# Per-parity completion semaphores for the stores of the turned delta-net rows, with the matching waits on the sync and scalar queues

A Trainium2 kernel in raw Bass, reviewed for correctness before it was run.

## The reference

~~~python
import math
import jax, jax.numpy as jnp
from jax import lax
import numpy as np
D_MODEL = 1024
BATCH = 1
SEQ = 1024
DEPTH = 1
DEC_BATCH = 8
DEC_SEQ = 1
PAST_LEN = 1024
PAGE_SIZE = 128
DIL_GROUPS = ((128, 1), (512, 4), (2048, 16))
N_GROUPS = len(DIL_GROUPS)
HEADS_PER_GROUP = 4
ATT_HEADS = N_GROUPS * HEADS_PER_GROUP
ATT_HEAD_DIM = 64
ATT_WIDTH = ATT_HEADS * ATT_HEAD_DIM
ATT_OUT_WIDTH = HEADS_PER_GROUP * ATT_HEAD_DIM
ALIBI_EXP = 8.0
DN_HEADS = 4
DN_HEAD_DIM = 128
DN_WIDTH = DN_HEADS * DN_HEAD_DIM
DN_CONV = 4
DN_CHUNK = 64
DT_MIN = 1e-3
DT_MAX = 1e-1
D_FF = 2816
FFN_CONV = 3
DEEPNORM_ALPHA = (2 * DEPTH) ** 0.25
DEEPNORM_BETA = (8 * DEPTH) ** -0.25
LN_EPS = 1e-5
RMS_EPS = 1e-6
OFF_DN_QKV = 3 * ATT_WIDTH
OFF_DN_Z = OFF_DN_QKV + 3 * DN_WIDTH
OFF_DN_BETA = OFF_DN_Z + DN_WIDTH
OFF_DN_A = OFF_DN_BETA + DN_HEADS
OFF_GATE = OFF_DN_A + DN_HEADS
IN_WIDTH = OFF_GATE + 2 * D_MODEL
kernel_name = 'hybrid_dilated_attn_gated_deltanet_convffn_deepnorm_step'
def _layer_norm(x, g, b):
    xf = x.astype(jnp.float32)
    mu = jnp.mean(xf, axis=-1, keepdims=True)
    var = jnp.mean(jnp.square(xf - mu), axis=-1, keepdims=True)
    return ((xf - mu) * lax.rsqrt(var + LN_EPS) * g.astype(jnp.float32) + b.astype(jnp.float32)).astype(x.dtype)
def _l2norm(x):
    return x * lax.rsqrt(jnp.sum(jnp.square(x), axis=-1, keepdims=True) + RMS_EPS)
def _causal_dwconv(x, w, prev):
    width, t = w.shape[0], x.shape[1]
    xp = jnp.concatenate([prev.astype(x.dtype), x], axis=1)
    out = w[0] * xp[:, :t]
    for j in range(1, width):
        out = out + w[j] * xp[:, j:j + t]
    return out, xp[:, t:]
def _alibi_slopes():
    h = jnp.arange(1, ATT_HEADS + 1, dtype=jnp.float32)
    return jnp.exp2(-ALIBI_EXP * h / ATT_HEADS).reshape(N_GROUPS, HEADS_PER_GROUP)
def _dilated_prompt(q, k, v, window, dilation, slopes):
    b, t, h, e = q.shape
    steps = window // dilation
    n_sub = t // dilation
    n_blk = -(-n_sub // steps)
    pad = n_blk * steps - n_sub
    def to_blocks(a):
        a = a.reshape(b, n_sub, dilation, h, e).transpose(0, 2, 1, 3, 4)
        a = jnp.pad(a, ((0, 0), (0, 0), (0, pad), (0, 0), (0, 0)))
        return a.reshape(b, dilation, n_blk, steps, h, e)
    def with_prev(a):
        prev = jnp.pad(a[:, :, :-1], ((0, 0), (0, 0), (1, 0), (0, 0), (0, 0), (0, 0)))
        return jnp.concatenate([prev, a], axis=3)
    qb = to_blocks(q)
    kb = with_prev(to_blocks(k))
    vb = with_prev(to_blocks(v))
    s = jnp.einsum('brnqhe,brnkhe->brnhqk', qb, kb, preferred_element_type=jnp.float32) * (e ** -0.5)
    qi = jnp.arange(steps)[:, None]
    kj = jnp.arange(2 * steps)[None, :]
    dist = steps + qi - kj
    blk = jnp.arange(n_blk)[:, None, None]
    valid = (dist >= 0) & (dist <= steps) & ((blk > 0) | (kj >= steps))
    bias = -slopes[:, None, None] * (dilation * dist).astype(jnp.float32)
    s = jnp.where(valid[:, None], s + bias, -jnp.inf)
    m = jnp.max(s, axis=-1, keepdims=True)
    p = jnp.exp(s - m)
    l = jnp.sum(p, axis=-1, keepdims=True)
    o = jnp.einsum('brnhqk,brnkhe->brnqhe', (p / l).astype(v.dtype), vb, preferred_element_type=jnp.float32)
    lse = (m + jnp.log(l))[..., 0].transpose(0, 1, 2, 4, 3)
    def from_blocks(a):
        a = a.reshape(b, dilation, n_blk * steps, *a.shape[4:])[:, :, :n_sub]
        return jnp.swapaxes(a, 1, 2).reshape(b, t, *a.shape[3:])
    return from_blocks(o), from_blocks(lse)
def _dilated_step(q, k_ext, v_ext, n_past, window, dilation, slopes):
    b, s_new, h, e = q.shape
    steps = window // dilation
    back = jnp.arange(steps + 1)
    idx = n_past + jnp.arange(s_new)[:, None] - dilation * back[None, :]
    valid = idx >= 0
    idx = jnp.maximum(idx, 0)
    kg = jnp.take(k_ext, idx, axis=1)
    vg = jnp.take(v_ext, idx, axis=1)
    sc = jnp.einsum('bshe,bsihe->bshi', q, kg, preferred_element_type=jnp.float32) * (e ** -0.5)
    bias = -slopes[:, None] * (dilation * back).astype(jnp.float32)
    sc = jnp.where(valid[:, None, :], sc + bias, -jnp.inf)
    m = jnp.max(sc, axis=-1, keepdims=True)
    p = jnp.exp(sc - m)
    l = jnp.sum(p, axis=-1, keepdims=True)
    o = jnp.einsum('bshi,bsihe->bshe', (p / l).astype(v_ext.dtype), vg, preferred_element_type=jnp.float32)
    return o, (m + jnp.log(l))[..., 0]
def _combine_groups(outs, lses):
    w = jax.nn.softmax(jnp.stack(lses, axis=0), axis=0)
    return jnp.sum(w[..., None] * jnp.stack(outs, axis=0), axis=0)
def _delta_chunked(q, k, v, beta, g):
    b, t, h, dk = q.shape
    dv = v.shape[-1]
    c = DN_CHUNK
    nc = t // c
    def chunks(a):
        return a.reshape(b, nc, c, h, a.shape[-1]).transpose(1, 0, 3, 2, 4)
    qc, kc, vc = chunks(q), chunks(k), chunks(v)
    bc = chunks(beta[..., None])
    gcum = jnp.cumsum(chunks(g[..., None])[..., 0], axis=-1)
    tri = jnp.tril(jnp.ones((c, c), dtype=bool))
    tri_strict = jnp.tril(jnp.ones((c, c), dtype=bool), -1)
    decay = jnp.exp(jnp.where(tri, gcum[..., :, None] - gcum[..., None, :], -jnp.inf))
    kk = jnp.einsum('nbhid,nbhjd->nbhij', kc * bc, kc)
    lower = jnp.where(tri_strict, kk * decay, 0.0) + jnp.eye(c, dtype=jnp.float32)
    rhs = jnp.concatenate([vc * bc, kc * bc * jnp.exp(gcum)[..., None]], axis=-1)
    sol = lax.linalg.triangular_solve(lower, rhs, left_side=True, lower=True, unit_diagonal=True)
    u0, wk = sol[..., :dv], sol[..., dv:]
    attn = jnp.einsum('nbhid,nbhjd->nbhij', qc, kc) * decay
    q_dec = qc * jnp.exp(gcum)[..., None]
    k_dec = kc * jnp.exp(gcum[..., -1:] - gcum)[..., None]
    g_last = jnp.exp(gcum[..., -1])
    def step(s, xs):
        u0_, wk_, attn_, qd_, kd_, gl_ = xs
        u = u0_ - jnp.einsum('bhid,bhde->bhie', wk_, s)
        o = jnp.einsum('bhid,bhde->bhie', qd_, s) + jnp.einsum('bhij,bhje->bhie', attn_, u)
        s = s * gl_[..., None, None] + jnp.einsum('bhid,bhie->bhde', kd_, u)
        return s, o
    s0 = jnp.zeros((b, h, dk, dv), jnp.float32)
    s_fin, o = lax.scan(step, s0, (u0, wk, attn, q_dec, k_dec, g_last))
    return o.transpose(1, 0, 3, 2, 4).reshape(b, t, h, dv), s_fin
def _delta_recurrent(q, k, v, beta, g, s0):
    def step(s, xs):
        q_, k_, v_, b_, g_ = xs
        s = s * jnp.exp(g_)[..., None, None]
        u = b_[..., None] * (v_ - jnp.einsum('bhd,bhde->bhe', k_, s))
        s = s + jnp.einsum('bhd,bhe->bhde', k_, u)
        return s, jnp.einsum('bhd,bhde->bhe', q_, s)
    xs = (jnp.swapaxes(q, 0, 1), jnp.swapaxes(k, 0, 1), jnp.swapaxes(v, 0, 1),
          jnp.swapaxes(beta, 0, 1), jnp.swapaxes(g, 0, 1))
    s_fin, o = lax.scan(step, s0, xs)
    return jnp.swapaxes(o, 0, 1), s_fin
def _deltanet(qkv_pre, z, b_raw, a_raw, conv_prev, s_prev, w_conv, a_log, dt_bias, w_norm):
    bsz, t = qkv_pre.shape[:2]
    qkv, conv_new = _causal_dwconv(qkv_pre, w_conv, conv_prev)
    qkv = jax.nn.silu(qkv.astype(jnp.float32)).reshape(bsz, t, 3, DN_HEADS, DN_HEAD_DIM)
    q = _l2norm(qkv[:, :, 0]) * (DN_HEAD_DIM ** -0.5)
    k = _l2norm(qkv[:, :, 1])
    v = qkv[:, :, 2]
    beta = jax.nn.sigmoid(b_raw.astype(jnp.float32))
    g = -jnp.exp(a_log.astype(jnp.float32)) * jax.nn.softplus(a_raw.astype(jnp.float32) + dt_bias.astype(jnp.float32))
    if s_prev is None:
        o, s_new = _delta_chunked(q, k, v, beta, g)
    else:
        o, s_new = _delta_recurrent(q, k, v, beta, g, s_prev.astype(jnp.float32))
    zf = z.astype(jnp.float32).reshape(bsz, t, DN_HEADS, DN_HEAD_DIM)
    o = o * lax.rsqrt(jnp.mean(jnp.square(o), axis=-1, keepdims=True) + RMS_EPS) * w_norm.astype(jnp.float32) * jax.nn.silu(zf)
    return o.reshape(bsz, t, DN_WIDTH).astype(qkv_pre.dtype), conv_new, s_new.astype(qkv_pre.dtype)
def _conv_ffn(h, prev, w_up, w_conv, b_conv, w_down):
    up = h @ w_up
    a, gate = up[..., :D_FF], up[..., D_FF:]
    a_c, buf_new = _causal_dwconv(a, w_conv, prev)
    return (jax.nn.gelu(a_c + b_conv) * gate) @ w_down, buf_new
def _layer(x, kv_prev, dn_conv_prev, dn_s_prev, ffn_prev, lp):
    b, t, _ = x.shape
    prompt = kv_prev is None
    if prompt:
        dn_conv_prev = jnp.zeros((b, DN_CONV - 1, 3 * DN_WIDTH), x.dtype)
        ffn_prev = jnp.zeros((b, FFN_CONV - 1, D_FF), x.dtype)
    proj = x @ lp['w_in']
    qkv_a = proj[..., :OFF_DN_QKV].reshape(b, t, 3, N_GROUPS, HEADS_PER_GROUP, ATT_HEAD_DIM)
    slopes = _alibi_slopes()
    outs, lses, kv_new = [], [], []
    for gi, (window, dil) in enumerate(DIL_GROUPS):
        q, k, v = qkv_a[:, :, 0, gi], qkv_a[:, :, 1, gi], qkv_a[:, :, 2, gi]
        kv = jnp.stack([k, v], axis=2)
        if prompt:
            o, lse = _dilated_prompt(q, k, v, window, dil, slopes[gi])
            keep = min(window, t)
            kv_new.append(kv[:, t - keep:])
        else:
            n_past = kv_prev[gi].shape[1]
            kv_ext = jnp.concatenate([kv_prev[gi].astype(x.dtype), kv], axis=1)
            o, lse = _dilated_step(q, kv_ext[:, :, 0], kv_ext[:, :, 1], n_past, window, dil, slopes[gi])
            kv_new.append(kv_ext[:, -n_past:])
        outs.append(o)
        lses.append(lse)
    o_att = _combine_groups(outs, lses).reshape(b, t, ATT_OUT_WIDTH).astype(x.dtype)
    o_dn, dn_conv_new, dn_s_new = _deltanet(
        proj[..., OFF_DN_QKV:OFF_DN_Z], proj[..., OFF_DN_Z:OFF_DN_BETA],
        proj[..., OFF_DN_BETA:OFF_DN_A], proj[..., OFF_DN_A:OFF_GATE],
        dn_conv_prev, dn_s_prev, lp['w_dn_conv'], lp['dn_a_log'], lp['dn_dt_bias'], lp['dn_onorm_w'])
    gate = jax.nn.sigmoid(proj[..., OFF_GATE:].astype(jnp.float32))
    merged = gate[..., :D_MODEL] * (o_att @ lp['w_att_out']) + gate[..., D_MODEL:] * (o_dn @ lp['w_dn_out'])
    mix = merged.astype(x.dtype) @ lp['w_o']
    h = _layer_norm(DEEPNORM_ALPHA * x + mix, lp['ln1_g'], lp['ln1_b'])
    f, ffn_new = _conv_ffn(h, ffn_prev, lp['w_up'], lp['w_ffn_conv'], lp['b_ffn_conv'], lp['w_down'])
    y = _layer_norm(DEEPNORM_ALPHA * h + f, lp['ln2_g'], lp['ln2_b'])
    return y, (kv_new[0], kv_new[1], kv_new[2], dn_conv_new, dn_s_new, ffn_new)
def setup_inputs(seed: int = 0) -> dict:
    key = jax.random.key(seed)
    ks = jax.random.split(key, 24)
    f32 = jnp.float32
    def nrm(k, shape, scale):
        return jax.random.normal(k, shape, f32) * scale
    lw = [min(w, PAST_LEN) for w, _ in DIL_GROUPS]
    def kv_shape(n):
        return (DEPTH, DEC_BATCH, n, 2, HEADS_PER_GROUP, ATT_HEAD_DIM)
    dt = jnp.exp(jax.random.uniform(ks[11], (DEPTH, DN_HEADS), f32, math.log(DT_MIN), math.log(DT_MAX)))
    return {
        'x_prompt': nrm(ks[0], (BATCH, SEQ, D_MODEL), 1.0),
        'x_sample': nrm(ks[1], (DEC_BATCH, DEC_SEQ, D_MODEL), 1.0),
        'cache_kv_w128': nrm(ks[2], kv_shape(lw[0]), 1.0),
        'cache_kv_w512': nrm(ks[3], kv_shape(lw[1]), 1.0),
        'cache_kv_w2048': nrm(ks[4], kv_shape(lw[2]), 1.0),
        'state_dn_conv': nrm(ks[5], (DEPTH, DEC_BATCH, DN_CONV - 1, 3 * DN_WIDTH), 1.0),
        'state_dn_S': nrm(ks[6], (DEPTH, DEC_BATCH, DN_HEADS, DN_HEAD_DIM, DN_HEAD_DIM), 0.3),
        'state_ffn_conv': nrm(ks[7], (DEPTH, DEC_BATCH, FFN_CONV - 1, D_FF), 1.0),
        'w_in': nrm(ks[8], (DEPTH, D_MODEL, IN_WIDTH), D_MODEL ** -0.5),
        'w_dn_conv': nrm(ks[9], (DEPTH, DN_CONV, 3 * DN_WIDTH), DN_CONV ** -0.5),
        'dn_a_log': jnp.log(jax.random.uniform(ks[10], (DEPTH, DN_HEADS), f32, 1.0, 16.0)),
        'dn_dt_bias': dt + jnp.log(-jnp.expm1(-dt)),
        'dn_onorm_w': 1.0 + nrm(ks[12], (DEPTH, DN_HEAD_DIM), 0.02),
        'w_att_out': nrm(ks[13], (DEPTH, ATT_OUT_WIDTH, D_MODEL), ATT_OUT_WIDTH ** -0.5 * DEEPNORM_BETA),
        'w_dn_out': nrm(ks[14], (DEPTH, DN_WIDTH, D_MODEL), DN_WIDTH ** -0.5 * DEEPNORM_BETA),
        'w_o': nrm(ks[15], (DEPTH, D_MODEL, D_MODEL), D_MODEL ** -0.5 * DEEPNORM_BETA),
        'ln1_g': 1.0 + nrm(ks[16], (DEPTH, D_MODEL), 0.02),
        'ln1_b': nrm(ks[17], (DEPTH, D_MODEL), 0.02),
        'w_up': nrm(ks[18], (DEPTH, D_MODEL, 2 * D_FF), D_MODEL ** -0.5),
        'w_ffn_conv': nrm(ks[19], (DEPTH, FFN_CONV, D_FF), FFN_CONV ** -0.5),
        'b_ffn_conv': nrm(ks[20], (DEPTH, D_FF), 0.02),
        'w_down': nrm(ks[21], (DEPTH, D_FF, D_MODEL), D_FF ** -0.5 * DEEPNORM_BETA),
        'ln2_g': 1.0 + nrm(ks[22], (DEPTH, D_MODEL), 0.02),
        'ln2_b': nrm(ks[23], (DEPTH, D_MODEL), 0.02),
    }
def reference(x_prompt, x_sample, cache_kv_w128, cache_kv_w512, cache_kv_w2048, state_dn_conv,
              state_dn_S, state_ffn_conv, w_in, w_dn_conv, dn_a_log, dn_dt_bias, dn_onorm_w,
              w_att_out, w_dn_out, w_o, ln1_g, ln1_b, w_up, w_ffn_conv, b_ffn_conv, w_down,
              ln2_g, ln2_b):
    def layer_params(l):
        return {'w_in': w_in[l], 'w_dn_conv': w_dn_conv[l], 'dn_a_log': dn_a_log[l],
                'dn_dt_bias': dn_dt_bias[l], 'dn_onorm_w': dn_onorm_w[l], 'w_att_out': w_att_out[l],
                'w_dn_out': w_dn_out[l], 'w_o': w_o[l], 'ln1_g': ln1_g[l], 'ln1_b': ln1_b[l],
                'w_up': w_up[l], 'w_ffn_conv': w_ffn_conv[l], 'b_ffn_conv': b_ffn_conv[l],
                'w_down': w_down[l], 'ln2_g': ln2_g[l], 'ln2_b': ln2_b[l]}
    yp, ys = x_prompt, x_sample
    p_states, s_states = [], []
    for l in range(DEPTH):
        lp = layer_params(l)
        yp, st_p = _layer(yp, None, None, None, None, lp)
        p_states.append(st_p)
        ys, st_s = _layer(ys, (cache_kv_w128[l], cache_kv_w512[l], cache_kv_w2048[l]),
                          state_dn_conv[l], state_dn_S[l], state_ffn_conv[l], lp)
        s_states.append(st_s)
    def stacked(states, i):
        return jnp.stack([st[i] for st in states], axis=0)
    return (yp, ys,
            stacked(p_states, 0), stacked(p_states, 1), stacked(p_states, 2),
            stacked(p_states, 3), stacked(p_states, 4), stacked(p_states, 5),
            stacked(s_states, 0), stacked(s_states, 1), stacked(s_states, 2),
            stacked(s_states, 3), stacked(s_states, 4), stacked(s_states, 5))
_drawn_inputs = setup_inputs
def setup_inputs(seed=0):
    import zlib
    import numpy as np
    out = dict(_drawn_inputs(seed))
    spreads = {}
    factors = {'dn_onorm_w': 94.533,
     'ln1_g': 2.725,
     'ln1_b': 2.711,
     'b_ffn_conv': 8.0,
     'ln2_g': 22.248,
     'ln2_b': 22.95,
     'w_att_out': 3.276}
    for name, (base, spread) in spreads.items():
        noise = np.random.default_rng([zlib.crc32(name.encode()), seed]).standard_normal(out[name].shape)
        drawn = base * np.exp(spread * noise) if base else spread * noise
        out[name] = __import__('jax').numpy.asarray(drawn.astype(out[name].dtype))
    for name, factor in factors.items():
        out[name] = (out[name] * factor).astype(out[name].dtype)
    return out
~~~

## The kernel before

This version failed with a semaphore race:

~~~text
SemaphoreRace: SP (I-199) increments semaphore 214:turned_stored from 64 to 80 and is not ordered after Activation (I-16723)'s wait for it >= 64, which can be met by SP (I-159) (incremented it to 16), SP (I-160) (incremented it to 32), SP (I-161) (incremented it to 48), SP (I-162) (incremented it to 64) and also by SP (I-160) (incremented it to 32), SP (I-161) (incremented it to 48), SP (I-162) (incremented it to 64) and this update: on hardware the wait may pass after either.
~~~

Parts that the change does not touch are left out, as marked.

~~~python
import numpy as np
import concourse.bass as bass
from concourse import mybir
from contextlib import ExitStack
F32 = mybir.dt.float32
F32R = mybir.dt.float32r
ALU = mybir.AluOpType
ACT = mybir.ActivationFunctionType
AX = mybir.AxisListType
P = 128
D_MODEL, SEQ, SAMPLES = 1024, 1024, 8
D_FF = 2816
DIL = ((128, 1), (512, 4), (2048, 16))
GROUPS, HPG, HD = 3, 4, 64
ATT_W = GROUPS * HPG * HD
DN_H, DN_D = 4, 128
TOK = SEQ + SAMPLES
THIRDS = 3
TW = TOK // THIRDS
KT = D_MODEL // P
FT = D_FF // P
OFF_DN = 3 * ATT_W
OFF_Z = OFF_DN + 3 * DN_H * DN_D
OFF_BA = OFF_Z + DN_H * DN_D
OFF_GATE = OFF_BA + 2 * DN_H
ALPHA = 2.0 ** 0.25
LN_EPS, RMS_EPS = 1e-5, 1e-6
NEG = -1e30
N_CONSTS = 3
CONV_PARTS = ((0, 2 * TW, 2), (2 * TW, SEQ, 3))
CONV_STEPS = 4 * len(CONV_PARTS)
SAMPLE_STEPS = 7
FFN_STEPS = 12
SMALL_0, SMALL_S = 5, 19
BLOCKS = 8
TILES = SEQ // P
PAST = (128, 512, 1024)
SKEYS = (8, 8, 4)
SK = sum(SKEYS)
X_PIECES = ((0, 1), (1, 2), (2, 4), (4, 8))
U_BLK = 10
U_DN = 18
U_Z = U_DN + 12
U_GATE = U_Z + DN_H
U_BRANCH = U_GATE + 16
EARLY = 4
GATE_UNITS = 16
BESIDE_TILE = (2, 1, 1, 1, 1, 1, 1, 1, 1)
BESIDE_SAMPLES = GATE_UNITS - EARLY - sum(BESIDE_TILE)
U_MIX = U_BRANCH + KT
U_FFN = U_MIX + KT
PIECES = (8, 8, 6)
SPOTS, SPOT = 4, TW // 4
PAIRS = KT // 2
LAST_USED = 3 * (U_FFN - U_BRANCH + len(PIECES) * KT)
UNITS = U_FFN + sum(2 * n + KT for n in PIECES)
U_LAST = UNITS - KT
C_ID, C_DNW, C_FFW, C_FFB, C_G1, C_B1, C_G2, C_B2, C_INV, C_ON, C_R, C_FOLD, C_END = np.cumsum(
    [0, P, 12 * 4, FT * 3, FT, KT, KT, KT, KT, 1, 1, P, 8]).tolist()
HB = P // 2
QB = HB // 2
D_TRI, D_NEG, D_ONE, D_LEV, D_IDQ, D_END = np.cumsum([0, P, P, P, 5 * QB, QB]).tolist()
def third(j):
    return slice(j * TW, (j + 1) * TW)
def build(nc, I, O):
    ctx = ExitStack()
    with ctx:
        def sem(name):
            return ctx.enter_context(nc.semaphore(name))
        def held(stack, name, shape, dt=F32):
            return stack.enter_context(nc.sbuf_tensor(name, shape, dt))
        att_scr = nc.dram_tensor("att_scr", [GROUPS, SEQ, HPG * 66], F32).ap()
        dn_scr = nc.dram_tensor("dn_scr", [16, P, TOK], F32).ap()
        g_scr = nc.dram_tensor("g_scr", [TILES, DN_H * P], F32).ap()
        gate_scr = nc.dram_tensor("gate_scr", [16, P, TOK], F32).ap()
        tok_scr = nc.dram_tensor("tok_scr", [12, SEQ, P], F32).ap()
# ... lines 77 to 110 left out
        with middle:
# ... lines 112 to 119 left out
            ET = held(middle, "ET", [P, 4, P])
# ... lines 121 to 172 left out
            gl = held(late, "gl", [P, TOK])
            fstate = held(late, "fstate", [P, FT, SAMPLES, 2])
            ftails = held(late, "ftails", [P, FT, 10])
            fs_pad = held(late, "fs_pad", [P, 1])
            lst = held(late, "lst", [P, THIRDS, 12])
            inv = held(late, "inv", [P, P])
            mt = ab[:, 0:TW]
            total, power = cc, gl
        with ExitStack() as part:
            dwh = held(part, "dwh", [P, KT - 1, PIECES[-1] * P], F32R)
            dwl = held(part, "dwl", [P, KT - 1, PIECES[-1] * P], F32R)
            dws = held(part, "dws", [P, KT - 3, PIECES[-1] * P])
        U = ctx.enter_context(nc.psum_tensor("U", [P, 3, 512], F32))
        B34 = ctx.enter_context(nc.psum_tensor("B34", [P, 2, 512], F32))
        B56 = ctx.enter_context(nc.psum_tensor("B56", [P, 2, 512], F32))
        B7 = ctx.enter_context(nc.psum_tensor("B7", [P, 512], F32))
        consts_in, wba_in, wba_split = sem("consts_in"), sem("wba_in"), sem("wba_split")
        piece_in = [sem(f"piece_in{i}") for i in range(4)]
        x_in, state_in = piece_in, piece_in
        x_hi, x_lo = sem("x_hi"), sem("x_lo")
        zeroed = sem("zeroed")
        w_in = [sem("w_in0"), sem("w_in1")]
        w_hi, w_lo = sem("w_hi"), sem("w_lo")
        slice_done = sem("slice_done")
        taken = sem("taken")
        ba_rows, ba_staged = sem("ba_rows"), sem("ba_staged")
        ba_done, ba_raw, ba_act, ba_dve = sem("ba_done"), sem("ba_raw"), sem("ba_act"), sem("ba_dve")
        bias_in = sem("bias_in")
        qk_staged, v_staged = sem("qk_staged"), sem("v_staged")
        s_done, biased, maxed, exped = sem("s_done"), sem("biased"), sem("maxed"), sem("exped")
        pt_done, pt_taken = sem("pt_done"), sem("pt_taken")
        v_done, v_taken = sem("v_done"), sem("v_taken")
        pv_done, o_taken = sem("pv_done"), sem("o_taken")
        o_stored = [sem("o_stored0"), sem("o_stored1")]
        kv_stored = sem("kv_stored")
        conv_step, conv_tanh, conv_out, conv_stored, tail_stored = (
            sem("conv_step"), sem("conv_tanh"), sem("conv_out"), sem("conv_stored"), sem("tail_stored"))
        small_step = sem("small_step")
        sample_rows = sem("sample_rows")
        samp_in, samp_pe, samp_act, samp_dve = sem("samp_in"), sem("samp_pe"), sem("samp_act"), sem("samp_dve")
        dcst_in, dn_in, z_in, att_in = sem("dcst_in"), sem("dn_in"), sem("z_in"), sem("att_in")
        used = sem("used")
        gates_in = [sem("gates_in0"), sem("gates_in1")]
        merged, m_high, m_low, acc_in = sem("merged"), sem("m_high"), sem("m_low"), sem("acc_in")
        ln_sq, ln_sum, ln_stat, ln_var, ln_root, ln_mean, ln_wide, ln_cent, ln_aff, h_high, h_low, ln_step = (
            sem(n) for n in ("ln_sq", "ln_sum", "ln_stat", "ln_var", "ln_root", "ln_mean", "ln_wide", "ln_cent", "ln_aff",
                             "h_high", "h_low", "ln_step"))
        fstate_in, f_zero, a_taken, f_step, f_gelu, f_prod, f_high, f_low = (
            sem(n) for n in ("fstate_in", "f_zero", "a_taken", "f_step", "f_gelu", "f_prod", "f_high", "f_low"))
        y_stored, ftail_stored = sem("y_stored"), sem("ftail_stored")
        last_in = [sem(f"last_in{n}") for n in range(3)]
        ds_in, ds_pe, ds_act, ds_dve, ds_scaled, ds_prod, ds_new, ds_o = (
            sem(n) for n in ("ds_in", "ds_pe", "ds_act", "ds_dve", "ds_scaled", "ds_prod", "ds_new", "ds_o"))
        half_set = sem("half_set")
        values_in = sem("values_in")
        ss_ready, rs_ready = sem("ss_ready"), sem("rs_ready")
        cf_pe, cf_dve, cf_act = sem("cf_pe"), sem("cf_dve"), sem("cf_act")
        g_turned, g_stored, g_in = sem("g_turned"), sem("g_stored"), sem("g_in")
        decay_sum, decay_exp, decay_weighted = sem("decay_sum"), sem("decay_exp"), sem("decay_weighted")
        front_done = sem("front_done")
        squared, k_summed, k_rooted = sem("squared"), sem("k_summed"), sem("k_rooted")
        kd_ready, vp_ready, at_ready = sem("kd_ready"), sem("vp_ready"), sem("at_ready")
        rows_turned, turned_stored, kq_in, v_in = sem("rows_turned"), sem("turned_stored"), sem("kq_in"), sem("v_in")
        lb_ready, xt_ready, xt_diag = sem("lb_ready"), sem("xt_ready"), sem("xt_diag")
        x_done, x_taken, y_done, y_taken, z_done, x_added, zt_done = (
            sem("x_done"), sem("x_taken"), sem("y_done"), sem("y_taken"), sem("z_done"), sem("x_added"), sem("zt_done"))
        ks_done, r_ready, qs_taken, u_done, u_taken, od_done, o_ready, s_ready = (
            sem("ks_done"), sem("r_ready"), sem("qs_taken"), sem("u_done"), sem("u_taken"), sem("od_done"),
            sem("o_ready"), sem("s_ready"))
        o_squared, o_summed, o_rooted, on_ready, on_done, of_ready, of_high, of_low = (
            sem("o_squared"), sem("o_summed"), sem("o_rooted"), sem("on_ready"), sem("on_done"), sem("of_ready"),
            sem("of_high"), sem("of_low"))
        ae_ready, ae_exp, ao_ready, ao_done, ao_high, ao_low = (
            sem("ae_ready"), sem("ae_exp"), sem("ao_ready"), sem("ao_done"), sem("ao_high"), sem("ao_low"))
        gate_stored, dn_step, shifted, state_stored = (
            [sem("gate_stored0"), sem("gate_stored1")], sem("dn_step"), sem("shifted"), sem("state_stored"))
        GT = (0, 12, 6)
        S_FILLS = (5, 3, 21, 27, 4)
        ALL_QKV = 3 * U_DN
        def pairs(eng, first, count):
            with eng.Fori(0, count // 2) as i:
                for half in (0, 1):
                    yield i * 2 + (first + half), half, i
        def peeled(first, count):
            for n in range(first, first + count):
                yield n, n % 2, None
        def after(eng, s, n):
            if not (isinstance(n, int) and n <= 0):
                eng.wait_ge(s, n)
        def bulk(eng):
            yield from peeled(0, 2)
            yield from pairs(eng, 2, U_BLK - 2)
        class Steps:
            def __init__(self, eng, s):
                self.eng, self.s, self.base, self.n = eng, s, 0, 0
            def item(self, index, per):
                self.base, self.n, self.per = index * per, 0, per
            def link(self, ins):
                self.n += 1
                ins.then_inc(self.s, 1)
                self.eng.wait_ge(self.s, self.base + self.n)
        def blocks_of(eng, before_group=None):
            for b, par, _ in peeled(0, 2):
                yield b, par, 0, b, b > 0, "att"
            for b, par, i in pairs(eng, 2, 6):
                yield b, par, 0, b, True, "att"
            if before_group:
                before_group(1)
            for b, par, _ in peeled(BLOCKS, 2):
                yield b, par, 1, (0, par), par == 1, "dn"
            for b, par, i in pairs(eng, BLOCKS + 2, BLOCKS - 2):
                yield b, par, 1, (i + 1, par), par == 1, "dn"
            if before_group:
                before_group(2)
            for b, par, i in pairs(eng, 2 * BLOCKS, 4):
                yield b, par, 2, i * 2 + par, False, "dn"
            for b, par, _ in peeled(2 * BLOCKS + 4, 2):
                yield b, par, 2, b - 2 * BLOCKS, False, "z"
            for b, par, i in pairs(eng, 2 * BLOCKS + 6, 2):
                yield b, par, 2, i * 2 + (6 + par), False, "z"
        def cols(tiles, g, n):
            if g == 0:
                return tiles[:, :, bass.ds(n * P, P)]
            v = tiles.rearrange("p j (i d) -> p j d i", d=DIL[g][1])
            if g == 1:
# ... lines 298 to 307 left out
        LO, HI = slice(0, HB), slice(HB, P)
        QUARTER = [slice(n * QB, (n + 1) * QB) for n in range(4)]
# ... lines 310 to 313 left out
        QUARTERS = 18
        LEVELS = 6
# ... lines 316 to 334 left out
        FILLS = {1: (0, 0, 4, 1, (2, 0, 2, 0, 0, 2), 2), 2: (0, 0, 8, 2, (2, 1, 2, 1, 1, 3), 4)}
# ... lines 336 to 341 left out
        MIX_SLICE = 3 * U_MIX
        MIX_USED = 3 * (U_MIX - U_BRANCH)
        MIX_PAIRS = {17: ((0, 0), (0, 1)), 18: ((0, 2),), 19: ((0, 3),), 20: ((1, 0),), 21: ((1, 1),), 22: ((1, 2),)}
        MIX_AFFINE = {19: ((0, 0), (0, 1)), 20: ((0, 2), (0, 3)), 21: ((1, 0),), 22: ((1, 1),), 23: ((1, 2),)}
# ... lines 346 to 348 left out
            c = slice(f % 2 * KT * P, (f % 2 + 1) * KT * P)
            return tuple(h[:, f // 2 - 1].rearrange("p k t -> p (k t)")[:, c] for h in (hh, hl))
        def last_slices():
            for j in range(THIRDS):
                for f in range(KT):
                    yield j, f, j * KT + f
        LAST_PAIRS = {13: ((0, 0),), 14: ((0, 1),), 16: ((0, 2), (0, 3)), 19: ((1, 0),), 20: ((1, 1),), 21: ((1, 2),)}
        LAST_AFFINE = {14: ((0, 0),), 15: ((0, 1),), 17: ((0, 2), (0, 3)), 20: ((1, 0),), 21: ((1, 1),), 22: ((1, 2),)}
        LN_CENTRED = (PAIRS, THIRDS * PAIRS + PAIRS)
        LAST_SUMS = {5: (0, 1), 6: (2, 3), 7: (4, 5), 8: (6, 7), 15: (14, 15), 16: (), 22: (21, 22), 23: (23,)}
        SUMMED = {}
        for s in range(5, 3 * KT):
            for n in LAST_SUMS.get(s, (s - 1,)):
                SUMMED[n] = s
        def two(q):
            return slice(2 * q, 2 * q + 2)
        def ffn_tiles(eng, f0, n):
            if f0 == 0:
                yield from peeled(0, 2)
                yield from pairs(eng, 2, n - 2)
            else:
                yield from pairs(eng, 0, n)
        def opening(f0, p):
            return f0 == 0 and isinstance(p, int) and p == 0
        LN_BANKS = ((B34[:, 0, :], B34[:, 1, :]), (B56[:, 0, :], B56[:, 1, :]), (B34[:, 0, :], B34[:, 1, :]))
        OPEN_A, OPEN_B = (U[:, 0, 0:TW], U[:, 2, 0:TW], U[:, 0, 0:TW]), (U[:, 1, 0:TW], B7[:, 0:TW], U[:, 2, 0:TW])
        def pieces():
            f0, u0, before = 0, U_FFN, 3 * (U_FFN - U_BRANCH)
            for n in PIECES:
                yield n, f0, u0, before
                f0, u0, before = f0 + n, u0 + 2 * n + KT, before + 3 * KT
        block = ctx.enter_context(nc.Block())
        @block.sync
        def _(sp):
            sp.dma_start(stage[:, 0, :], I["wu"][0]).then_inc(w_in[0], 16)
            for i, (a, b) in enumerate(X_PIECES):
                sp.dma_start(xraw[:, a:b, :], I["xT"][:, a:b, :]).then_inc(x_in[i], 16)
            sp.dma_start(stage[:, 1, :], I["wu"][1]).then_inc(w_in[1], 16)
            def load(u, par):
                sp.wait_ge(w_lo, u - 1)
                sp.dma_start(stage[:, par, :], I["wu"][bass.ds(u, 1)].squeeze(0)).then_inc(w_in[par], 16)
            sp.dma_start(O["dnrows"], I["dnrows"][:, 1:3, :]).then_inc(shifted, 16)
            sp.dma_start(O["ffnrows"], I["ffnrows"][:, 1:2, :]).then_inc(shifted, 16)
            for u, par, _ in bulk(sp):
                load(u + 2, par)
            def next_bias(g):
                sp.wait_ge(biased, g * BLOCKS)
                sp.dma_start(bias[:], I["bias"][g]).then_inc(bias_in, 16)
                if g == 2:
                    sp.wait_ge(taken, ALL_QKV)
                    for grp in range(GROUPS):
                        keep = min(DIL[grp][0], SEQ)
                        sp.dma_start(O[f"kv{grp}"], qkv[:, GT[grp] + 2:GT[grp] + 6, SEQ - keep:TOK]).then_inc(
                            kv_stored, 16)
            def rows_out(f, n):
                sp.wait_ge(conv_out, f + 2)
                sp.dma_start(dn_scr[bass.ds(f, 1), :, 0:n].squeeze(0), thb[:, 0:n]).then_inc(conv_stored, 16)
            def turned_out(f, par):
                sp.wait_ge(rows_turned, f + 1)
                for q in range(4):
                    dst = tok_scr[bass.ds(f, 1)].squeeze(0).rearrange("(n t) (q e) -> q t n e", t=QB, e=QB)[q]
                    sp.dma_start(dst, pre[QUARTER[q], par, 3:3 + SEQ].rearrange("t (n e) -> t n e", e=QB)).then_inc(
                        turned_stored, 16)
            def cached(n, dst, sems):
                g, t = ((0, 0), (0, 1), (2, 0), (1, 0), (1, 1))[n]
                a = dst is vals
                src = I[f"cache{g}"].rearrange("b (c j d) e -> (b c) j d e", c=16, d=DIL[g][1])
                sp.dma_start(dst[:, n], src[:, 4 * t:4 * t + 4, 0, 256 * a:256 * a + 256]).then_inc(sems, 16)
            for b, par, g, n, prev, kind in blocks_of(sp, next_bias):
                load(b + (U_BLK + 2), par)
                if isinstance(b, int) and b in (2 * BLOCKS + 4, 2 * BLOCKS + 5):
                    sp.wait_ge(kv_stored, 48)
                    for m in ((0, 1) if b == 2 * BLOCKS + 4 else (2, 3, 4)):
                        cached(m, keys, samp_in)
                if kind != "att" and not (isinstance(b, int) and b == BLOCKS):
                    first_z = isinstance(b, int) and b == 2 * BLOCKS + 4
                    rows_out(b - (BLOCKS + 1), SEQ if kind == "dn" or first_z else TOK)
                    if kind == "dn" or first_z:
                        turned_out(b - (BLOCKS + 1), 1 - par)
                    if isinstance(b, int) and b == 2 * BLOCKS + 5:
                        sp.wait_ge(conv_step, 12 * CONV_STEPS + SAMPLE_STEPS)
                        sp.dma_start(O["dnconv"], tails[:]).then_inc(tail_stored, 16)
                        sp.wait_ge(sample_rows, 2)
                        sp.dma_start(dn_scr[0:12, :, SEQ:TOK].rearrange("f p b -> p f b"), sacc[:, 1]).then_inc(
                            tail_stored, 16)
                sp.wait_ge(o_taken, b + 1)
                src = obuf[:, par, :, :].rearrange("p h c -> p (h c)")
                if g == 0:
                    sp.dma_start(att_scr[0][bass.ds(b * P, P), :], src).then_inc(o_stored[par], 16)
                elif g == 1:
                    dst = att_scr[1].rearrange("(i d) c -> d i c", d=4)
                    sp.dma_start(dst[bass.ds(n[0], 1), par * P:(par + 1) * P, :].squeeze(0), src).then_inc(
                        o_stored[par], 16)
                else:
                    dst = att_scr[2].rearrange("(i d) c -> d i c", d=16)
                    for r in range(2):
                        sp.dma_start(dst[bass.ds(n * 2 + r, 1)].squeeze(0), src[64 * r:64 * r + 64, :]).then_inc(
                            o_stored[par], 16)
            rows_out(2 * BLOCKS - 1, TOK)
            sp.wait_ge(conv_stored, 16 * 16)
            sp.wait_ge(turned_stored, 64 * 12)
            sp.wait_ge(tail_stored, 32)
            for par in (0, 1):
                sp.wait_ge(o_stored[par], 16 * (4 + 4 + 8))
            sp.wait_ge(pv_done, 24)
            sp.wait_ge(conv_out, 17)
            sp.dma_start(dcst[:], I["dcst"]).then_inc(dcst_in, 16)
            sp.dma_start(sbias[:], I["sbias"]).then_inc(samp_in, 16)
            sp.dma_start(rt[:], I["rt"]).then_inc(samp_in, 16)
            def gate_out(u, par):
                sp.wait_ge(taken, (u + 1) * 3)
                sp.dma_start(gate_scr[bass.ds(u - U_GATE, 1)].squeeze(0), gth[:, par, :]).then_inc(gate_stored[par], 16)
            def qk_rows(t):
                sp.dma_start(dqk[:, t % 2], dn_scr[0:8, :, t * P:(t + 1) * P].rearrange("f p t -> p f t")).then_inc(
                    dn_in, 16)
            def kq_turned(t):
                sp.dma_start(qkt[:], tok_scr[0:8, t * P:(t + 1) * P, :].rearrange("f t e -> t f e")).then_inc(kq_in, 16)
            def v_turned(t):
                sp.dma_start(dv[:], tok_scr[8:12, t * P:(t + 1) * P, :].rearrange("f t e -> t f e")).then_inc(v_in, 16)
            def decays(t):
                sp.dma_start(ET[:].rearrange("p h q -> p (h q)"), g_scr[t:t + 1, :].to_broadcast([P, DN_H * P])).then_inc(
                    g_in, 16)
            load(U_GATE + 2, 0)
            for n in range(SK // 4):
                cached(n, vals, values_in)
            kq_turned(0)
            qk_rows(0)
            v_turned(0)
            sp.wait_ge(g_turned, 1)
            sp.dma_start(g_scr.rearrange("t (h q) -> (t h) q", h=DN_H), gT[:]).then_inc(g_stored, 16)
            sp.wait_ge(g_stored, 16)
            decays(0)
            for x in range(EARLY - 1):
                load(U_GATE + 3 + x, (x + 1) % 2)
                gate_out(U_GATE + x, x % 2)
            gate_out(U_GATE + EARLY - 1, (EARLY - 1) % 2)
            for i, u, units in tiles():
                load(u + 2, u % 2)
                if i < TILES:
                    if i > 0:
                        sp.wait_ge(ao_low, i + 1)
                    sp.dma_start(abuf[:].rearrange("p g h c -> p g (h c)"),
                                 att_scr[:, i * P:(i + 1) * P, :].rearrange("g t c -> t g c")).then_inc(att_in, 16)
                if i > 0:
                    after(sp, of_ready, i - 1)
                    sp.dma_start(zin[:], dn_scr[12:16, :, (i - 1) * P:i * P].rearrange("f p t -> p f t")).then_inc(z_in, 16)
                if i + 1 < TILES:
                    sp.wait_ge(decay_weighted, i + 1)
                    decays(i + 1)
                    after(sp, ks_done, i)
                    qk_rows(i + 1)
                    sp.wait_ge(kd_ready, i + 1)
                    kq_turned(i + 1)
                for x in range(1, units):
                    gate_out(u + x - 1, (u + x - 1) % 2)
                    load(u + x + 2, (u + x) % 2)
                if i + 1 < TILES:
                    sp.wait_ge(vp_ready, i + 1)
                    v_turned(i + 1)
                gate_out(u + units - 1, (u + units - 1) % 2)
            sp.wait_ge(s_ready, TILES + 1)
            sp.dma_start(O["pS"], S[:]).then_inc(state_stored, 16)
            def gates_of(f, par):
# ... lines 512 to 1113 left out
                after(pe, used, before + s - 2)
                pe.wait_ge(w_lo, U_LAST + f + 1)
                ks = range(PIECES[-1])
                whf, wlf = (wh[:, 0], wl[:, 0]) if f == 0 else (dwh[:, f - 1], dwl[:, f - 1])
                for k in ks:
                    if s == 0 and k == ks[-1]:
                        pe.wait_ge(f_low, FT)
                    c = slice(k * P, (k + 1) * P)
                    if k == 2 and s in (10, 13, 17, 19):
                        {10: ln_stats, 13: ln_spread, 17: ln_stats, 19: ln_spread}[s](1, s // 16)
                    for m, (a, b) in enumerate(((whf, xh), (wlf, xh), (whf, xl))):
                        ins = nc.tensor.matmul(U[:, s % 3, 0:TW], a[:, c], b[:, k, third(j)], start=k == 0 and m == 0,
                                               stop=k == ks[-1] and m == 2)
                ins.then_inc(slice_done, 1)
            ln_stats(1, 2)
            ln_spread(1, 2)
        @block.scalar
        def _(act):
            act.dma_start(wba[:], I["wba"]).then_inc(wba_in, 16)
            act.dma_start(cst[:], I["cst"]).then_inc(consts_in, 16)
            act.dma_start(sconv[:], I["sconv"]).then_inc(consts_in, 16)
            act.dma_start(bac[:], I["bac"].to_broadcast([P, 2, DN_H])).then_inc(consts_in, 16)
            def high(u, par):
                act.wait_ge(w_in[par], (u - par) * 8 + 16)
                after(act, slice_done, u * 3 - 3)
                nc.scalar.activation(wh[:, par, :], stage[:, par, :], ACT.Copy).then_inc(w_hi, 1)
            def take(u, j, dst):
                act.wait_ge(slice_done, u * 3 + (j + 1))
                nc.scalar.activation(dst, U[:, j, 0:TW], ACT.Copy).then_inc(taken, 1)
            high(0, 0)
            for i, (a, b) in enumerate(X_PIECES):
                act.wait_ge(x_in[i], 16)
                for k in range(a, b):
                    nc.scalar.activation(xh[:, k, :], xraw[:, k, :], ACT.Copy).then_inc(x_hi, 1)
                if i == 0:
                    act.wait_ge(wba_in, 16)
                    nc.scalar.activation(wbr[:, :, 0:8], wba[:], ACT.Copy).then_inc(wba_split, 1)
            act.dma_start(bias[:], I["bias"][0]).then_inc(bias_in, 16)
            act.wait_ge(x_lo, KT)
            for u, par, _ in bulk(act):
                high(u + 1, 1 - par)
                for j in range(THIRDS):
                    take(u, j, qkv[:, bass.ds(u, 1), third(j)].squeeze(1))
            act.wait_ge(ba_raw, 1)
            act.wait_ge(ba_dve, 1)
            nc.scalar.activation(babuf[:, 2], babuf[:, 0], ACT.Tanh, scale=0.5).then_inc(ba_act, 1)
            nc.scalar.activation(babuf[:, 4], babuf[:, 3], ACT.Exp, scale=-1.0).then_inc(ba_act, 1)
            nc.scalar.activation(bac[:, 0, :], bac[:, 0, :], ACT.Exp).then_inc(ba_act, 1)
            act.wait_ge(ba_dve, 2)
            nc.scalar.activation(babuf[:, 5], babuf[:, 4], ACT.Ln).then_inc(ba_act, 1)
            act.wait_ge(zeroed, 1)
            for b, par, g, n, prev, kind in blocks_of(act):
                u = b + U_BLK
                parts = 2 if prev else 1
                high(u + 1, 1 - par)
                def take_part(j):
                    if kind == "att":
                        take(u, j, qkv[:, bass.ds(u, 1), third(j)].squeeze(1))
                        return
                    if j == 0:
                        act.wait_ge(conv_out, b - BLOCKS)
                        if kind == "dn" or isinstance(b, int) and b < 2 * BLOCKS + 6:
                            after(act, turned_stored, (b - (BLOCKS + 1)) * 64)
                    take(u, j, pre[:, par, 3 + j * TW:3 + (j + 1) * TW])
                take_part(0)
                act.wait_ge(v_done, b + 1)
                after(act, pv_done, b)
                nc.scalar.activation(vtok[:, par, :], B7[:, 0:256], ACT.Copy).then_inc(v_taken, 1)
                act.wait_ge(maxed, b + 1)
                after(act, pt_done, b)
                after(act, o_stored[par], stored_before(b, par, g, n))
                for slot in range(HPG):
                    h = (slot % 2) * 2 + slot // 2
                    ins = nc.scalar.activation(pb[:, slot, 0:parts, :], sb[:, slot, 0:parts, :], ACT.Exp,
                                               bias=nmax[:, slot:slot + 1], accum_out=obuf[:, par, h, 64:65])
                ins.then_inc(exped, 1)
                take_part(1)
                act.wait_ge(pt_done, b + 1)
                after(act, pv_done, b)
                if parts == 2:
                    src, dst = B56[:, :, :], pts[:].rearrange("p (a c) k -> p a (c k)", a=2)
                else:
                    src = B56[:].rearrange("p a (c t k) -> p a c t k", t=2, k=P)[:, :, :, 0, :]
                    dst = pts[:].rearrange("p (a c t) k -> p a c t k", a=2, t=2)[:, :, :, 0, :]
                nc.scalar.activation(dst, src, ACT.Copy).then_inc(pt_taken, 1)
                take_part(2)
                if kind != "att":
                    f = b - BLOCKS
                    after(act, conv_stored, f * 16)
                if kind == "dn":
                    act.wait_ge(conv_step, f * CONV_STEPS + CONV_STEPS)
                    nc.scalar.activation(thb[:, 0:SEQ], cb[:, 0:SEQ], ACT.Tanh, scale=0.5).then_inc(conv_tanh, 1)
                elif kind == "z":
                    act.wait_ge(taken, u * 3 + 3)
                    nc.scalar.activation(thb[:], pre[:, par, 3:3 + TOK], ACT.Tanh, scale=0.5).then_inc(conv_tanh, 1)
                    if isinstance(b, int) and b == 2 * BLOCKS + 4:
                        act.wait_ge(conv_step, 12 * CONV_STEPS + SAMPLE_STEPS)
                        nc.scalar.activation(sacc[:, 1], sacc[:, 0], ACT.Tanh, scale=0.5).then_inc(sample_rows, 1)
            def start_unit(u, par):
                high(u + 1, 1 - par)
            def quarter(u, par, j, c):
                if c == 5:
                    act.wait_ge(slice_done, u * 3 + (j + 1))
                    if j == 0:
                        after(act, gate_stored[par], (u - (U_GATE + par)) * 8)
                    nc.scalar.activation(gth[:, par, third(j)], U[:, j, 0:TW], ACT.Tanh, scale=0.5).then_inc(taken, 1)
            beside = Beside(U_GATE, 0, EARLY, quarter, start_unit)
            act.wait_ge(samp_pe, 1)
            act.wait_ge(pv_done, 24)
            act.wait_ge(kv_stored, 48)
            flat = sq[:].rearrange("b g k e -> b (g k e)")
            nc.scalar.activation(flat[:, 0:1024], B34[0:SAMPLES, :, :], ACT.Copy)
            nc.scalar.activation(flat[:, 1024:2048], B56[0:SAMPLES, :, :], ACT.Copy)
            nc.scalar.activation(flat[:, 2048:2304], B7[0:SAMPLES, 0:256], ACT.Copy).then_inc(samp_act, 1)
            act.wait_ge(samp_act, 1)
            nc.scalar.activation(sq[:, :, 0, :], sq[:, :, 0, :], ACT.Copy, scale=HD ** -0.5).then_inc(samp_act, 1)
            beside.run(S_FILLS[0])
            act.wait_ge(samp_pe, 2)
            nc.scalar.activation(qb[:, 0:2, :], B34[:, 0, :], ACT.Copy)
            nc.scalar.activation(qb[:, 2, :], B34[:, 1, 0:256], ACT.Copy).then_inc(samp_act, 1)
            beside.run(S_FILLS[1])
            act.wait_ge(cf_pe, 1)
            nc.scalar.activation(gT[:], B56[0:DN_H * TILES, 0, 0:P], ACT.Copy).then_inc(g_turned, 1)
            nc.scalar.activation(cf[:, 1, 0:32], B7[:, 0:32], ACT.Exp)
            nc.scalar.activation(cf[:, 2, 0:32], B7[:, 32:64], ACT.Exp).then_inc(cf_act, 1)
# ... lines 1239 to 1253 left out
            def squares(t):
                act.wait_ge(kq_in, 16 * t + 16)
                nc.scalar.activation(sqk[:], qkt[:, 4:8, :], ACT.Square, scale=0.5).then_inc(squared, 1)
                nc.scalar.activation(qkt[:, 0:4, :], qkt[:, 0:4, :], ACT.Square, scale=0.5).then_inc(squared, 1)
# ... lines 1258 to 1283 left out
            def value_sides(t):
                act.wait_ge(k_rooted, t + 1)
                act.wait_ge(v_in, 16 * t + 16)
                for h in range(DN_H):
                    ins = nc.scalar.activation(vp[:, t % 2, h, :], dv[:, h, :], ACT.Identity, bias=0.0,
# ... lines 1289 to 1463 left out
        def _(dve):
# ... lines 1465 to 1504 left out
            def silu(b, par, kind):
                dve.wait_ge(conv_tanh, b - (BLOCKS - 1))
                n, src = (SEQ, cb[:, 0:SEQ]) if kind == "dn" else (TOK, pre[:, par, 3:3 + TOK])
                nc.vector.scalar_tensor_tensor(thb[:, 0:n], thb[:, 0:n], 1.0, src, ALU.add, ALU.mult).then_inc(conv_out, 1)
# ... lines 1509 to 1516 left out
            for b, par, g, n, prev, kind in blocks_of(dve):
# ... lines 1518 to 1537 left out
                nc.vector.tensor_reduce(nmax[:], sb[:, :, 0:parts, :], AX.XY, ALU.max, negate=True).then_inc(maxed, 1)
                if kind != "att" and not (isinstance(b, int) and b == BLOCKS):
                    first_z = isinstance(b, int) and b == 2 * BLOCKS + 4
                    silu(b - 1, 1 - par, "dn" if kind == "dn" or first_z else "z")
                    if kind == "dn" or first_z:
                        dve.wait_ge(conv_out, b - (BLOCKS - 1))
                        nc.vector.transpose(pre[:, 1 - par, 3:3 + SEQ], thb[:, 0:SEQ]).then_inc(rows_turned, 1)
                if kind == "dn":
                    f = b - BLOCKS
                    cv.item(f, CONV_STEPS)
                    dnw = [cst[:, bass.ds(f * 4 + (C_DNW + i), 1)] for i in range(4)]
# ... lines 1549 to 1555 left out
                    nc.vector.tensor_scalar(tails[:, bass.ds(f, 1), :].squeeze(1), pre[:, par, SEQ:SEQ + 11], 1.0, None,
                                            ALU.mult)
                if isinstance(b, int) and b == 2 * BLOCKS + 4:
                    sample_conv()
                if isinstance(b, int) and b == 2 * BLOCKS + 5:
                    dve.wait_ge(sample_rows, 1)
                    nc.vector.scalar_tensor_tensor(sacc[:, 1], sacc[:, 1], 1.0, sacc[:, 0], ALU.add, ALU.mult).then_inc(
# ... lines 1563 to 1568 left out
                nc.vector.tensor_scalar(obuf[:, par, :, 0:64], B7[:, 256:512].rearrange("p (h e) -> p h e", e=64),
                                        1.0, None, ALU.mult).then_inc(o_taken, 1)
            silu(2 * BLOCKS + 7, 1, "z")
            def mark(ins):
                ins.then_inc(samp_dve, 1)
# ... lines 1574 to 1586 left out
            CACHED = ((0, 2), (2, 1), (3, 2))
# ... lines 1588 to 2068 left out
OUTS = {"kv0": (P, 4, 136), "kv1": (P, 4, 520), "kv2": (P, 4, TOK), "dnconv": (P, 12, 11), "shift0": (SAMPLES, 127, 512),
# ... lines 2070 to 2087 left out
def kernel(**inputs):
# ... lines 2089 to 2092 left out
    ins = {name[3:]: nc.dram_tensor(name, a.shape, mybir.dt.from_np(a.dtype), kind="ExternalInput").ap()
           for name, a in arrays.items()}
    outs = {name: nc.dram_tensor("out_" + name, shape, F32, kind="ExternalOutput").ap() for name, shape in OUTS.items()}
# ... lines 2096 to 2100 left out
~~~

## The change

The convolved q, k and v rows are turned in 32×32 blocks into the spare half of `pre` and stored to `tok_scr` by four DMAs per row tile. The scalar engine must not refill that half of `pre` until its four stores have landed. The single counter let increments for the next tile, in the other half, meet a wait meant for this one. Giving each half of `pre` its own semaphore, and scaling the waits to 64 per use of that half, makes each wait attributable to one set of stores.

~~~diff
--- before.py
+++ after.py
@@ -231,9 +231,10 @@
         decay_sum, decay_exp, decay_weighted = sem("decay_sum"), sem("decay_exp"), sem("decay_weighted")
         front_done = sem("front_done")
         squared, k_summed, k_rooted = sem("squared"), sem("k_summed"), sem("k_rooted")
         kd_ready, vp_ready, at_ready = sem("kd_ready"), sem("vp_ready"), sem("at_ready")
-        rows_turned, turned_stored, kq_in, v_in = sem("rows_turned"), sem("turned_stored"), sem("kq_in"), sem("v_in")
+        rows_turned, kq_in, v_in = sem("rows_turned"), sem("kq_in"), sem("v_in")
+        turned_stored = [sem("turned_stored0"), sem("turned_stored1")]
         lb_ready, xt_ready, xt_diag = sem("lb_ready"), sem("xt_ready"), sem("xt_diag")
         x_done, x_taken, y_done, y_taken, z_done, x_added, zt_done = (
             sem("x_done"), sem("x_taken"), sem("y_done"), sem("y_taken"), sem("z_done"), sem("x_added"), sem("zt_done"))
         ks_done, r_ready, qs_taken, u_done, u_taken, od_done, o_ready, s_ready = (
@@ -407,9 +408,9 @@
                 sp.wait_ge(rows_turned, f + 1)
                 for q in range(4):
                     dst = tok_scr[bass.ds(f, 1)].squeeze(0).rearrange("(n t) (q e) -> q t n e", t=QB, e=QB)[q]
                     sp.dma_start(dst, pre[QUARTER[q], par, 3:3 + SEQ].rearrange("t (n e) -> t n e", e=QB)).then_inc(
-                        turned_stored, 16)
+                        turned_stored[par], 16)
             def cached(n, dst, sems):
                 g, t = ((0, 0), (0, 1), (2, 0), (1, 0), (1, 1))[n]
                 a = dst is vals
                 src = I[f"cache{g}"].rearrange("b (c j d) e -> (b c) j d e", c=16, d=DIL[g][1])
@@ -445,9 +446,10 @@
                         sp.dma_start(dst[bass.ds(n * 2 + r, 1)].squeeze(0), src[64 * r:64 * r + 64, :]).then_inc(
                             o_stored[par], 16)
             rows_out(2 * BLOCKS - 1, TOK)
             sp.wait_ge(conv_stored, 16 * 16)
-            sp.wait_ge(turned_stored, 64 * 12)
+            for par in (0, 1):
+                sp.wait_ge(turned_stored[par], 64 * 6)
             sp.wait_ge(tail_stored, 32)
             for par in (0, 1):
                 sp.wait_ge(o_stored[par], 16 * (4 + 4 + 8))
             sp.wait_ge(pv_done, 24)
@@ -1172,9 +1174,9 @@
                         return
                     if j == 0:
                         act.wait_ge(conv_out, b - BLOCKS)
                         if kind == "dn" or isinstance(b, int) and b < 2 * BLOCKS + 6:
-                            after(act, turned_stored, (b - (BLOCKS + 1)) * 64)
+                            after(act, turned_stored[par], (b - (BLOCKS + par)) * 32)
                     take(u, j, pre[:, par, 3 + j * TW:3 + (j + 1) * TW])
                 take_part(0)
                 act.wait_ge(v_done, b + 1)
                 after(act, pv_done, b)
~~~

## The check

The check is the build for the chip, then a run in the instruction-level simulator with its race detector on. The run must end, and the outputs must be finite and agree with the reference within bounds. The ways it can end:

A. it passes
B. a data race: two accesses to the same memory (SBUF, PSUM or DRAM) that nothing orders, a PSUM bank conflict among them
C. a semaphore race: a wait that different increments can meet, or an increment or clear that is not ordered with a wait and can change what the wait sees
D. deadlock or hang: instructions wait on each other for ever, whether the build finds the cycle, the simulator stops, or the run times out
E. NaN or inf turns up in an output or on the way
F. wrong values: finite, but they differ from the reference by more than the check allows
G. a read of memory that was never written or still holds another tile's data, or an access out of bounds
H. the build refuses the kernel: no space, an operand or instruction that the hardware rules do not allow, or a check of the builder such as low-precision accumulation
I. the chip stops the program with an error

## The review, before the run

**Counts on the new semaphores.** `turned_out(f, par)` runs for blocks 9 to 20, so f is 0..11, and even f goes to parity 0. Each call adds 4 × 16 = 64, so each semaphore ends at 384, which equals `64 * 6`.

ACT waits for `(b - (BLOCKS + par)) * 32`:
- Blocks 8 and 9 give 0 and are skipped.
- Block 10 gives 64 on parity 0 (f = 0), and block 11 gives 64 on parity 1 (f = 1).
- Block 16 gives 256 (f = 0, 2, 4, 6).
- Blocks 20 and 21 give 384, covering f = 10 and f = 11.

Each value covers exactly the previous user of that half of `pre`. In the loops the expression reduces to a multiple of the loop variable plus a constant, as before.

**The semaphore race.** The next increment on one parity is for f+2. It waits for `rows_turned`, which follows `silu`, which follows the tanh of tile f+2. ACT issues that tanh after its wait for tile f. The chain is closed, so the reported race is gone. The Trainium skill's DMA page supports one semaphore per in-flight slot.

**Deadlock.** The f = 11 store is issued in SP's block 20, and ACT needs it in block 21. The set of stores awaited is no stricter than before.

**Layout.** `pre[32q+t, 3+32n+e]` holds feature 32q+e of token 32n+t. The `(n t) (q e) -> q t n e` destination puts it in the right place. SP waits for both parities before it reads `tok_scr`.

**Semaphore supply.** `turned_stored` was number 214. By count, the last one moves from 253 to 254, below 256, with little room.

**Readers of `thb`: the place that deserves the least trust.** `thb` is a single buffer. Tile f has two readers after `silu`: the `rows_out` DMA, and the DVE `nc.vector.transpose(pre[:, 1 - par, 3:3 + SEQ], thb[:, 0:SEQ])`. ACT overwrites `thb` with the next tanh.

For a "dn" block ACT waits for `conv_stored`, then for `conv_step` at `f * CONV_STEPS + CONV_STEPS`. DVE takes the conv steps of tile f after the transpose of tile f-1, so both readers are covered.

For block 20, the first "z" block, there is no such `conv_step` wait before the tanh. ACT executes `after(act, conv_stored, f * 16)` with f = 12 (192), then `act.wait_ge(taken, u * 3 + 3)` on its own counter, then writes `thb[:]`. The 192nd count comes from `rows_out(11)`, which waits only for `conv_out` ≥ 13, the increment of `silu(19)`. The transpose of f = 11 is issued after that `silu` and signals only `rows_turned`.

SP waits for `rows_turned` in `turned_out(11)`, after `rows_out(11)` was already issued. ACT learns of it through `turned_stored[1]` ≥ 384, but only in block 21.

ACT's other waits in block 20 do not help:
- `maxed` ≥ 21 precedes `silu(19)` in DVE order.
- `o_stored` and `w_in` come from earlier SP blocks.
- `pt_done` and `slice_done` come from PE; nothing shown makes PE wait on DVE work after this transpose.
- The wait for `12 * CONV_STEPS + SAMPLE_STEPS` follows the tanh.

So the DVE read of `thb` for f = 11 and the ACT write of `thb` for the first z row are unordered. The DMA probably takes longer than the transpose, so values would likely be right, but a happens-before detector should object. The earlier run stopped around blocks 10 and 11 and would not have reached this.

**Less visible.** `qk_rows(1)` is issued with `after(sp, ks_done, 0)`, which is no wait, on the single `dn_in`. Whether that is safe is left open here. `kq_in` and `v_in` look ordered by `kd_ready` and `vp_ready`.

Chances: A 19%, B 64%, C 7%, D 2%, E 1%, F 3%, G 1%, H 2%, I 1%.

Forecast: B

## The result

The version failed with a data race.

~~~text
RaceCondition: Single-core race (core 0)
WRITE(thb) without proper synchronization with prior op READ(thb) which is DVE instruction #303, but this WRITE is only synchronized with DVE instructions through #302.
Prior Instruction I-13750 : DVE StreamTranspose wait:S[conv_out]>=13 out=[dt.float32@pre_set+1038:[[2070, 128], [1, 1024]]] in=[dt.float32@thb_set:[[1032, 128], [1, 1024]]]  update:S[rows_turned]++1
Current Instruction I-11158 : ACT Activation wait:S[taken]>=93 out=[dt.float32@thb_set:[[1032, 128], [1, 1032]]] in=[dt.float32@pre_set+3:[[2070, 128], [1, 1032]], 0, 0.5, 0] func=ActivationFunctionType.Tanh  update:S[conv_tanh]++1
~~~

## The repair

A later version passed the same check. Against the failing version:

~~~diff
--- before.py
+++ after.py
@@ -1201,18 +1201,19 @@
                 take_part(2)
                 if kind != "att":
                     f = b - BLOCKS
                     after(act, conv_stored, f * 16)
                 if kind == "dn":
                     act.wait_ge(conv_step, f * CONV_STEPS + CONV_STEPS)
                     nc.scalar.activation(thb[:, 0:SEQ], cb[:, 0:SEQ], ACT.Tanh, scale=0.5).then_inc(conv_tanh, 1)
                 elif kind == "z":
                     act.wait_ge(taken, u * 3 + 3)
+                    act.wait_ge(rows_turned, 12)
                     nc.scalar.activation(thb[:], pre[:, par, 3:3 + TOK], ACT.Tanh, scale=0.5).then_inc(conv_tanh, 1)
                     if isinstance(b, int) and b == 2 * BLOCKS + 4:
                         act.wait_ge(conv_step, 12 * CONV_STEPS + SAMPLE_STEPS)
                         nc.scalar.activation(sacc[:, 1], sacc[:, 0], ACT.Tanh, scale=0.5).then_inc(sample_rows, 1)
             def start_unit(u, par):
                 high(u + 1, 1 - par)
             def quarter(u, par, j, c):
                 if c == 5:
                     act.wait_ge(slice_done, u * 3 + (j + 1))
~~~

## Why

**The lines.** `thb` is one buffer. After `silu` has finished row tile f in it, there are two readers. One is the SP store in `rows_out`. The other is the DVE instruction `nc.vector.transpose(pre[:, 1 - par, 3:3 + SEQ], thb[:, 0:SEQ]).then_inc(rows_turned, 1)`. ACT then writes the next tile's tanh over the same bytes. In the first "z" block nothing makes that write wait for the second reader.

**Which trip the message names.** The writer waits for `taken` ≥ 93. From `act.wait_ge(taken, u * 3 + 3)`, u is 30, and with u = b + `U_BLK` and `U_BLK` = 10, b is 20. That is `2 * BLOCKS + 4`, the first "z" block. The transpose waits for `conv_out` ≥ 13, from `b - (BLOCKS - 1)`, so it is also in block 20. Its output starts at `pre` + 1038. One half of `pre` is 2070 / 2 = 1035 wide, so this is half 1, column 3. It turns tile f = 11, the last of the twelve.

**Order of events.** In block 20, DVE runs `silu` on tile 11, which brings `conv_out` to 13, and then the transpose.
- The same 13 releases `rows_out(11)` on SP, which waits for `conv_out` ≥ `f + 2`. Its store brings `conv_stored` to 12 × 16 = 192.
- ACT passes `after(act, conv_stored, f * 16)` with f = 12, which is 192. It then passes `taken`, which its own takes of units 0 to 30 bring to 93, and writes `thb[:]`.

That path reaches back to `silu` and no further. The transpose comes next in DVE order and reports only on `rows_turned`. This fits the tool's wording: the read is DVE #303 and the write is synchronized through #302.

**Why the earlier blocks were safe.** A "dn" block waits for `conv_step` at `f * CONV_STEPS + CONV_STEPS` before its tanh. DVE begins the conv steps of tile f after the transpose of tile f − 1, so that wait covers the transpose by accident. A "z" block has no such wait before its tanh (block 20 waits for `conv_step`, for the sample rows, only after it), so the cover ends exactly there. ACT's wait in `take_part` does not replace it. In block 20 it is for parity 0 at (20 − 8) × 32 = 384, which covers tiles 0, 2, …, 10. Tile 11 is on parity 1 and is first awaited in block 21.

**Relation to the change.** Splitting `turned_stored` did not create the gap. In the version before, block 20 waited for (20 − 9) × 64 = 704, which is eleven tiles and again not tile 11. That run had stopped on a wait for 64, which belongs to block 10, so it never reported on block 20. The split removed that report, and the run went on to the next fault.

**The repair.** Its single line is `act.wait_ge(rows_turned, 12)`, placed before the "z" tanh. `rows_turned` gets one increment per transpose, and twelve tiles are turned, so the value 12 belongs to tile 11's transpose, the instruction named in the message. The increment sits on the transpose itself, so the read is over when the wait passes. This cures the fault and does not merely quiet the checker. In later "z" blocks the wait is already met and costs no ordering. It closes no cycle: the transpose needs `silu` of tile 11, which waits for ACT's tanh from the block before, and the DVE step in front of that `silu` is the one that raises `maxed`, which ACT has already awaited in block 20. The later version passed the check with the split semaphores unchanged.

**Not settled.** No run shows whether values were ever wrong. A wait in the first "z" block alone should be enough; not run.

## On a chip

The ordering is missing on the chip too, because engines are ordered only by semaphores (the Trainium skill, "Trainium Architecture — The Big Picture"). The overwrite would need the transpose to be still reading after the `rows_out` store has completed, and the skill's "DMA: Bandwidth & Descriptors" gives a DMA about 2 µs of fixed cost, so damage is probably rare. If it happened, z tanh values would enter the turned rows of tile 11, which `v_turned` reads from `tok_scr`; no chip run is shown.

## The review in hindsight

The review named the letter, the buffer, the block and both instructions. The deciding step was to list the readers of `thb` separately and ask what each "z" wait reaches: "The 192nd count comes from `rows_out(11)`, which waits only for `conv_out` ≥ 13, the increment of `silu(19)`. The transpose of f = 11 is issued after that `silu` and signals only `rows_turned`." The tool's #302 and #303 say the same.

It got there by working out why the "dn" blocks are safe and noticing that their cover is a `conv_step` wait which the "z" branch lacks. It then ruled out most of ACT's other waits in block 20, and `turned_stored[1]`, which arrives only in block 21. It also saw that the earlier run had stopped too soon to reach this place.

Its arithmetic on the new semaphores held: the reported race did not return, and the later version passed with those lines as they are. Its lesser doubt about `qk_rows(1)` and `dn_in` was left open and marked as such. The later version shows no change there and passed.

## What to carry to other kernels

When a buffer has two readers on different engines or queues, write down for each reader which wait of the next writer covers it. A completion count from one reader does not by itself show that the other is done.

When one branch of a loop is safe through a wait meant for something else, check the first trip of the branch that lacks that wait.

After repairing a fault that stopped a run early, review the later trips as well, since that run never reported on them.
